# A change to a kernel

A Trainium2 kernel in Tile. Each change is traced through the code before it is run; then its result is given, and at the end why.

## The inputs

From the reference program:

~~~python
D_MODEL = 1024
BATCH = 1
SEQ = 512
DEPTH = 1
HEAD_DIM = 128
HEADS_PER_GROUP = 4
DILATION_GROUPS = ((128, 1), (512, 4), (2048, 16))
N_GROUPS = 3
ATT_WIDTH = HEADS_PER_GROUP * HEAD_DIM
QKV_WIDTH = N_GROUPS * ATT_WIDTH
BAND_BLOCK = 128
LRU_WIDTH = D_MODEL
LRU_BLOCKS = 16
LRU_BLOCK_DIM = LRU_WIDTH // LRU_BLOCKS
CONV_WIDTH = 4
LRU_C = 8.0
N_BRANCHES = 2
NORM_EPS = 1e-6
NEG_INF = -1e30
SPLIT_SIZES = (QKV_WIDTH, QKV_WIDTH, QKV_WIDTH, ATT_WIDTH, LRU_WIDTH, LRU_WIDTH, N_BRANCHES * D_MODEL)
IN_WIDTH = 3 * QKV_WIDTH + ATT_WIDTH + 2 * LRU_WIDTH + N_BRANCHES * D_MODEL
DEPTH_2 = 2
HEAD_DIM_2 = 64
GM_GROUPS = 4
GM_CHUNK = 128
GM_WIDTH = GM_GROUPS * HEAD_DIM_2
DA_HEADS = 4
DA_QK_DIM = HEAD_DIM_2 // 2
DA_V_DIM = HEAD_DIM_2
DA_QK_WIDTH = DA_HEADS * 2 * DA_QK_DIM
DA_WIDTH = DA_HEADS * DA_V_DIM
NSA_HEADS = 8
NSA_KV_GROUPS = 2
NSA_WIDTH = NSA_HEADS * HEAD_DIM_2
NSA_KV_WIDTH = NSA_KV_GROUPS * HEAD_DIM_2
CMP_LEN = 32
CMP_STRIDE = 16
SLC_LEN = 64
def setup_inputs(seed=0):
    out = dict(first_inputs(seed))
    for name, value in second_inputs(seed + 1).items():
        if name != "x":
            out[name + "_2"] = value
    return out
def setup_inputs(seed=0):
    import zlib
    import numpy as np
    out = dict(_drawn_inputs(seed))
    spreads = {}
    factors = {'b_mod': 4.075,
     'g_pre': 3.17,
     'conv_b': 6.705,
     'b_rg': 64.0,
     'b_ig': 52.069,
     'g_post': 3.913,
     'gm_ln_g_2': 8.0,
     'gm_b_s_2': 2.962,
     'da_lambda_2': 8.0,
     'da_sub_g_2': 6.299,
     'nsa_cmp_pe_2': 48.731}
    for name, (base, spread) in spreads.items():
        noise = np.random.default_rng([zlib.crc32(name.encode()), seed]).standard_normal(out[name].shape)
        drawn = base * np.exp(spread * noise) if base else spread * noise
        out[name] = __import__('jax').numpy.asarray(drawn.astype(out[name].dtype))
    for name, factor in factors.items():
        out[name] = (out[name] * factor).astype(out[name].dtype)
    return out
~~~

## The kernel

This version passes the check below. Parts that the changes do not touch are left out, as marked.

~~~python
import math
import numpy as np
import concourse.bass as bass
import concourse.tile as tile
from concourse import mybir
F32 = mybir.dt.float32
F32R = mybir.dt.float32r
AF = mybir.ActivationFunctionType
ALU = mybir.AluOpType
AX = mybir.AxisListType.X
S = 512
D = 1024
NT = 4
KD = 8
# ... lines 15 to 25 left out
PR = {"ln_g": 0, "sub_g": 256, "lam": 320}
# ... lines 27 to 33 left out
NCC = _o
# ... lines 35 to 47 left out
    cc = np.zeros((128, NCC), f)
# ... lines 49 to 76 left out
class TagPool:
    def __init__(self, pool, bufs):
        self.pool, self.bufs = pool, bufs
    def tile(self, shape, dt, name, tag):
        return self.pool.tile(shape, dt, name=name, tag=tag, bufs=self.bufs[tag])
# ... lines 82 to 84 left out
        self.acc, self.last = {}, {}
    def chunk(self, c, hf):
        P, nc = self.P, self.P.nc
        sq = P.q()
        nc.scalar.activation(sq, self.xs[c][:, hf * 256:(hf + 1) * 256], AF.Square)
        if c == 0:
            self.acc[hf] = sq
        elif c < KD - 1:
            nc.gpsimd.tensor_tensor(self.acc[hf], self.acc[hf], sq, op=ALU.add)
        else:
            self.last[hf] = sq
    def rstd(self, hf):
        P, nc = self.P, self.P.nc
        ps = P.att()
# ... lines 99 to 102 left out
        st, r = P.t(2), P.t(2)
        nc.vector.tensor_scalar(st, ps[:, 0:2], 1.0 / D, EPS, op0=ALU.mult, op1=ALU.add)
        nc.gpsimd.tensor_tensor(r, st, P.mhalf.to_broadcast([128, 2]), op=ALU.pow)
# ... lines 106 to 110 left out
        nc.tensor.matmul(bc, P.ones, dg, start=True, stop=True)
        return bc
class NormMod(Norm):
# ... lines 114 to 116 left out
        self.hh, self.hl = [], []
    def finish(self, hf):
        P, nc = self.P, self.P.nc
        bc = self.rstd(hf)
        hs = slice(hf * 256, (hf + 1) * 256)
        for c in range(KD):
            if hf == 0:
                self.hh.append(P.s(F32R))
                self.hl.append(P.s(F32R))
            t = P.q()
            hi, lo = self.hh[c][:, hs], self.hl[c][:, hs]
            nc.vector.scalar_tensor_tensor(t, self.xs[c][:, hs], self.a[:, c:c + 1], bc, op0=ALU.mult, op1=ALU.mult)
            nc.scalar.activation(t, t, AF.Identity, bias=self.b[:, c:c + 1])
            nc.scalar.activation(hi, t, AF.Copy)
            nc.gpsimd.tensor_tensor(lo, t, hi.bitcast(F32), op=ALU.subtract)
class NormPost(Norm):
    def __init__(self, P, outs, gp, nxt):
        super().__init__(P, outs)
        self.gp, self.nxt = gp, nxt
    def finish(self, hf):
        P, nc = self.P, self.P.nc
        bc = self.rstd(hf)
        hs = slice(hf * 256, (hf + 1) * 256)
        for c in range(KD):
            t = P.q()
            nc.vector.scalar_tensor_tensor(t, self.xs[c][:, hs], self.gp[:, c:c + 1], bc, op0=ALU.mult, op1=ALU.mult)
            nc.vector.tensor_add(P.x[c][:, hs], P.x[c][:, hs], t)
            self.nxt.chunk(c, hf)
        self.nxt.finish(hf)
class NormFinal(Norm):
    def __init__(self, P):
        super().__init__(P, P.x)
    def finish(self, hf):
        P, nc = self.P, self.P.nc
        bc = self.rstd(hf)
        hs = slice(hf * 256, (hf + 1) * 256)
        for c in range(KD):
            t = P.q()
            nc.vector.scalar_tensor_tensor(t, self.xs[c][:, hs], P.col("final_g", c), bc, op0=ALU.mult, op1=ALU.mult)
            nc.sync.dma_start(P.out[c * 128:(c + 1) * 128, hs], t)
class Prog:
# ... lines 158 to 164 stand in the diff
        return f"{p}{self.uid}"
    def s(self, dt=F32, shape=(128, 512)):
        return self.sp.tile(list(shape), dt, name=self.nm("s"), tag="s")
    def sm(self, shape=(128, 1280), dt=F32):
        return self.sp.tile(list(shape), dt, name=self.nm("sm"), tag="sm")
    def pT(self, shape=(128, 1280), dt=F32):
        return self.sp.tile(list(shape), dt, name=self.nm("pT"), tag="pT")
    def q(self, dt=F32, shape=(128, 256)):
        return self.sp.tile(list(shape), dt, name=self.nm("q"), tag="q")
    def t(self, n=8):
        return self.tp.tile([128, n], F32, name=self.nm("t"), tag="t")
    def acc(self):
        return self.pa.tile([128, 512], F32, name=self.nm("acc"), tag="acc")
    def att(self):
        return self.pt.tile([128, 512], F32, name=self.nm("att"), tag="att")
# ... lines 180 to 182 left out
    def k(self, name, n, o=0):
        return self.cc[:, CC[name] + o:CC[name] + o + n]
    def evac(self, out, ps):
        self.flip ^= 1
        if self.flip:
            self.nc.scalar.activation(out, ps, AF.Copy)
# ... lines 189 to 194 stand in the diff
    def flush(self):
# ... lines 196 to 212 stand in the diff
            wd = ap.shape[1]
            self.nc.sync.dma_start(raw[:, :, c:c + wd], ap.rearrange("(k p) n -> p k n", p=128))
        return raw
    def split(self, src, hi, lo):
        self.nc.scalar.activation(hi, src, AF.Copy)
        self.nc.vector.tensor_sub(lo, src, hi.bitcast(F32))
    def wsplit(self, src, shape):
        hi = self.wp.tile(shape, F32R, name=self.nm("hi"), tag="hi")
        lo = self.wp.tile(shape, F32R, name=self.nm("lo"), tag="lo")
        h, l = hi, lo
        if len(src.shape) == 4:
            h = hi.rearrange("p k (a b) -> p k a b", a=src.shape[2])
            l = lo.rearrange("p k (a b) -> p k a b", a=src.shape[2])
        self.split(src, h, l)
        return hi, lo
    def mm3(self, ps, hi, lo, xh, xl, kc):
        mm = self.nc.tensor.matmul
        for k in range(kc):
            mm(ps, hi[:, k, :], xh[k], start=(k == 0), stop=False)
        for k in range(kc):
            mm(ps, lo[:, k, :], xh[k], start=False, stop=False)
        for k in range(kc):
            mm(ps, hi[:, k, :], xl[k], start=False, stop=(k == kc - 1))
    def linF(self, pieces, w, kc, xh, xl, cb, view=None):
        raw = self.wload(pieces, kc, w)
        for m in range(w // 128):
            src = raw[:, :, m * 128:(m + 1) * 128] if view is None else view(raw, m)
            hi, lo = self.wsplit(src, [128, kc, 128])
            ps = self.acc()
# ... lines 242 to 269 stand in the diff
        mm = self.nc.tensor.matmul
        done = [(*self.wsplit(src, [128, KD, 128]), self.acc() if n % 2 == 0 else self.att())
                for n, (src, _) in enumerate(tiles)]
        for hf in range(2):
            hs = slice(hf * 256, (hf + 1) * 256)
            for pair in (0, 2):
                for k in range(KD):
                    for hi, lo, ps in done[pair:pair + 2]:
                        mm(ps[:, hs], hi[:, k, :], xh[k][:, hs], start=(k == 0), stop=False)
                        mm(ps[:, hs], lo[:, k, :], xh[k][:, hs], start=False, stop=False)
# ... lines 280 to 311 stand in the diff
                else:
                    nc.vector.scalar_tensor_tensor(st["acc"], raw, cs[:, k:k + 1], st["acc"],
# ... lines 314 to 324 stand in the diff
    def ada_tasks(self, l):
        out = []
        w = self.A["w_ada_2"][l]
        for i in range(9):
            out += self.mod_tasks(w[:, i * D:(i + 1) * D], self.cs[:, 8:16],
                                  self.col("b_ada", l * 72 + i * 8, 8), self.modcol(3 + 9 * l + i))
        return out
    def run(self):
        tc = self.tc
        with tc.tile_pool(name="cst", bufs=1) as self.cp, \
             tc.tile_pool(name="wts", bufs=1) as wp, \
             tc.tile_pool(name="ada", bufs=1) as ap_, \
             tc.tile_pool(name="tiny", bufs=24) as self.tp, \
             tc.tile_pool(name="work", bufs=1) as sp, \
             tc.tile_pool(name="dram", bufs=1, space=bass.MemoryType.DRAM) as dp, \
# ... lines 340 to 346 stand in the diff
            self.block1()
            for l in range(2):
                self.layer(l)
    def setup(self):
# ... lines 351 to 356 stand in the diff
        self.ones = cp.tile([128, 128], F32, name="ones")
        nc.vector.memset(self.ones, 1.0)
        self.mhalf = cp.tile([128, 1], F32, name="mhalf")
        nc.vector.memset(self.mhalf, -0.5)
        self.euler = cp.tile([128, 1], F32, name="euler")
        nc.vector.memset(self.euler, math.e)
        self.cs = cp.tile([128, 16], F32, name="cs")
        t = self.t(16)
        nc.scalar.activation(t, self.col("c", 0, 16), AF.Tanh, scale=0.5)
# ... lines 366 to 381 stand in the diff
        nc, A = self.nc, self.A
        W = A["w_in"][0]
        a = self.der[:, 8:16]
        norm = NormMod(self, self.x, a, self.modcol(0))
        for c in range(KD):
            for hf in range(2):
                norm.chunk(c, hf)
        nc.vector.scalar_tensor_tensor(a, self.modcol(1), 1.0, self.col("g_pre", 0, 8),
                                       op0=ALU.add, op1=ALU.mult)
        for hf in range(2):
            norm.finish(hf)
        hh, hl = norm.hh, norm.hl
        self.mk = [self.s() for _ in range(3)]
        for i in range(3):
            nc.sync.dma_start(self.mk[i], A["cm"][i])
        vt = {}
        oa = []
        sga = {}
        def proj_v(pair):
            for g in range(3):
                vt[g] = [self.s() for _ in range(2)]
                def cb(tb, ps, g=g):
                    nc.scalar.activation(vt[g][tb // 2][:, (tb % 2) * 256:(tb % 2) * 256 + 256], ps, AF.Copy)
# ... lines 405 to 408 left out
        def put(dst):
            return lambda ps: nc.scalar.activation(dst, ps, AF.Copy)
        def proj_qk(j, first=0):
# ... lines 412 to 427 left out
        self.head([(raws[n // 2][:, :, (n % 2) * 128:(n % 2 + 1) * 128], put(qk[n // 2][n % 2]))
                   for n in range(4)], hh, hl)
# ... lines 430 to 432 left out
        for j in range(4):
            self.pipeline(self.units1(j, qk, dict(vt), sga, oa), (0, 2, 3))
# ... lines 435 to 438 left out
                qk = proj_qk(j + 1)
        self.lru_params()
        yh, yl = [], []
        def recurrent(p):
            us, sg = [], []
            self.linF([(0, W[:, 5120 + p * 256:5120 + p * 256 + 256])], 256, KD, hh, hl,
# ... lines 445 to 453 stand in the diff
        recurrent(0)
        oh, ol = [], []
        for j in range(4):
            o2 = (self.sm if j < 3 else self.pT)((128, 2, 512), F32R)
            halved(oa[j], o2[:, 0, :], o2[:, 1, :])
            oh.append(o2[:, 0, :])
            ol.append(o2[:, 1, :])
        mh, ml = [], []
        def gate(store):
            def cb(m, ps):
                t = self.s()
                nc.scalar.activation(t, ps, AF.Tanh, scale=0.5)
                store[m] = t
            return cb
        for p in range(4):
            ts = {}
            self.linF([(0, W[:, 7168 + p * 256:7168 + p * 256 + 256])], 256, KD, hh, hl, gate(ts))
            def cb(m, ps):
                nc.vector.scalar_tensor_tensor(ts[m], ts[m], 1.0, ps, op0=ALU.add, op1=ALU.mult)
                nc.sync.dma_start(self.spill[p * 2 + m], ts[m])
            self.linF([(0, A["w_pa"][0][:, p * 256:p * 256 + 256])], 256, 4, oh, ol, cb)
        for p in range(1, 4):
            recurrent(p)
        tb = {}
# ... lines 478 to 483 stand in the diff
                m1 = self.s()
                nc.sync.dma_start(m1, self.spill[c])
                nc.vector.scalar_tensor_tensor(tb[c], tb[c], 1.0, ps, op0=ALU.add, op1=ALU.mult)
                nc.vector.tensor_add(m1, m1, tb[c])
                hi, lo = self.s(F32R), self.s(F32R)
                halved(m1, hi, lo)
                mh.append(hi)
                ml.append(lo)
            self.linF([(0, A["w_pb"][0][:, p * 256:p * 256 + 256])], 256, KD, yh, yl, cb)
        wo = A["w_o"][0]
        outs = []
        def cbo(m, ps):
            o = self.s()
            nc.scalar.activation(o, ps, AF.Copy)
            outs.append(o)
# ... lines 499 to 504 left out
        self.tail([lambda p=p: self.wload([(0, wo[512:1024, p * 256:p * 256 + 256])], 4, 256) for p in range(4)],
                  mh[4:8], ml[4:8],
                  lambda c, hs, ps: nc.vector.tensor_add(outs[c][:, hs], outs[c][:, hs], ps),
                  NormPost(self, outs, gp, self.h))
    def units1(self, j, qk, v, sga, oa):
        nc = self.nc
        sc = -(128.0 ** -0.5)
        jj = j % 2
        sh = {}
        def unit(i):
# ... lines 515 to 538 left out
            def trans():
                pT = u["pT"] = self.pT()
                for b0 in range(0, nb, 4):
                    b1 = min(b0 + 4, nb)
                    tp = self.att()
# ... lines 544 to 563 left out
    def lru_params(self):
        nc, A = self.nc, self.A
# ... lines 566 to 571 left out
        nc.vector.tensor_scalar(z, y, 2.0, None, op0=ALU.add)
        nc.vector.reciprocal(z, z)
        nc.vector.tensor_mul(z, z, y)
        nc.vector.tensor_mul(z2, z, z)
        nc.vector.tensor_scalar(p, z2, 1.0 / 19, 1.0 / 17, op0=ALU.mult, op1=ALU.add)
        for d in (15, 13, 11, 9, 7, 5, 3, 1):
            nc.vector.tensor_mul(p, p, z2)
            nc.vector.tensor_scalar(p, p, 1.0 / d, None, op0=ALU.add)
        nc.vector.tensor_mul(p, p, z)
        mz = self.t(8)
        nc.vector.tensor_scalar(mz, lam, -1.0, 0.0, op0=ALU.mult, op1=ALU.max)
# ... lines 583 to 588 stand in the diff
        for w in ("w_rg", "w_ig"):
            src = A[w][0].rearrange("(c e) i j -> e i c j", e=2)
            bd = []
            for a in range(2):
                t = self.s(shape=(128, 4, 128))
                nc.gpsimd.memset(t, 0.0)
# ... lines 595 to 597 left out
            self.bd.append(bd)
    def conv(self, c, ps):
        nc = self.nc
        u, y = self.s(), self.s()
        nc.scalar.activation(u, ps, AF.Copy)
        nc.scalar.activation(y, ps, AF.Identity, bias=self.col("conv_b", c), scale=self.col("conv_w", c))
        for j in range(1, 4):
# ... lines 605 to 648 stand in the diff
        md = [self.modcol(3 + 9 * l + 3 * s + j) for j in range(3)]
        der = self.cp.tile([128, 16], F32, name=f"der{i}", tag="dern", bufs=2)
        nc.vector.scalar_tensor_tensor(der[:, 0:8], md[1], 1.0, self.col("norm_g", l * 24 + s * 8, 8),
                                       op0=ALU.add, op1=ALU.mult)
        nc.vector.tensor_scalar(der[:, 8:16], md[2], 1.0 if s == 1 else 0.25, None, op0=ALU.mult)
        nm = NormMod(self, self.x, der[:, 0:8], md[0])
        nm.gate = der[:, 8:16]
        return nm
    def upd(self, gate):
        def f(c, hs, ps):
            x = self.x[c][:, hs]
            self.nc.vector.scalar_tensor_tensor(x, ps, gate[:, c:c + 1], x, op0=ALU.mult, op1=ALU.add)
        return f
    def layer(self, l):
        nc, A = self.nc, self.A
        if l == 0:
            self.bg += self.ada_tasks(1)
        self.pr = self.cp.tile([128, NPR], F32, name=f"pr{l}", tag="pr")
        nc.sync.dma_start(self.pr, A["prow"][l].partition_broadcast(128))
        for s in range(3):
# ... lines 669 to 671 left out
            nxt = self.layer_norm_spec(3 * l + s + 1) if 3 * l + s < 5 else NormFinal(self)
# ... lines 673 to 677 left out
    def ffn(self, l, s, hh, hl, gate, nxt):
        nc, A = self.nc, self.A
        wg, wu, wd = A["ffn_w_gate_2"][l, s], A["ffn_w_up_2"][l, s], A["ffn_w_down_2"][l, s]
        upd = self.upd(gate)
        full = slice(0, S)
        def act(pg, pu, last):
# ... lines 684 to 687 left out
            if last is None:
                hi, lo = self.s(F32R), self.s(F32R)
# ... lines 690 to 694 left out
        for f0, f1 in ((0, 6), (6, 12), (12, 18), (18, 22)):
            aa = []
            for f in range(f0, f1, 2):
# ... lines 698 to 704 left out
                for m in range(2):
                    if f == 0:
                        ps = got[2 * m:2 * m + 2]
                    else:
                        ps = []
                        for r in (rg, ru):
                            hi, lo = self.wsplit(r[:, :, m * 128:(m + 1) * 128], [128, KD, 128])
# ... lines 712 to 729 left out
    def rope(self, ps, hd, cs, out):
# ... lines 731 to 733 left out
        nc.vector.tensor_mul(b, ps, cs[1])
        p2 = self.att()
        nc.tensor.matmul(p2, self.k(f"p{hd}", 128), b, start=True, stop=True)
        nc.vector.tensor_add(out, out, p2)
    def mix(self, l, hh, hl, gate, nxt):
        nc, A = self.nc, self.A
        W = A["w_in_2"][l]
        wo = A["w_out_2"][l]
        lam_init = 0.8 - 0.6 * math.exp(-0.3 * l)
        G = {}
        cs32 = self.rot(1)
        dq, dk, dv = [[self.s(), self.s()] for _ in range(3)]
        r0 = self.wload([(0, W[:, 1792:2048])], KD, 256)
        r1 = self.wload([(0, W[:, 512:768])], KD, 256)
        self.head([(r0[:, :, 0:128], lambda ps: G.update({0: self.im2col(l, 0, ps)})),
                   (r1[:, :, 0:128], lambda ps: self.rope(ps, 32, cs32, dq[0])),
# ... lines 750 to 758 stand in the diff
        nc.gpsimd.memset(vb, 0.0)
        y0 = [self.s() for _ in range(NT)]
        nlam = self.diff_lambda(l, lam_init)
        units = []
# ... lines 763 to 769 stand in the diff
            self.linF([(0, W[:, 2048:2176]), (128, W[:, 2304:2432])], 256, KD, hh, hl,
                      lambda m, ps: self.rope(ps, 64, st["cs"], kt[m]))
        def d_q(jp):
            self.linF([(0, W[:, 1280 + jp * 128:1408 + jp * 128]), (128, W[:, 1536 + jp * 128:1664 + jp * 128])],
# ... lines 774 to 787 stand in the diff
            ps = self.att()
            for tb in range(NT):
                nc.tensor.transpose(ps[:, tb * 128:(tb + 1) * 128], y0[tb][:, c * 128:(c + 1) * 128], self.ident)
            hi, lo = self.s(F32R), self.s(F32R)
            nc.scalar.activation(hi, ps, AF.Copy)
            nc.vector.tensor_sub(lo, ps, hi.bitcast(F32))
            yh.append(hi)
            yl.append(lo)
        upd = self.upd(gate)
# ... lines 797 to 809 stand in the diff
                nc.sync.dma_start(raw[g * 64:(g + 1) * 64, :, :],
# ... lines 811 to 817 stand in the diff
        v = ps.rearrange("p (c j e) -> p e j c", c=32, j=8)
        for e in range(2):
            for g in range(2):
                for h in range(2):
                    self.evac(g4[e * 64:(e + 1) * 64, h * 8:(h + 1) * 8, g, :],
                              v[g * 64:(g + 1) * 64, e, :, h:h + 31])
        gf = g4.rearrange("p j g c -> p j (g c)")
        pe = self.col("pe", (l * 2 + kv) * 16, 16)
        nc.vector.tensor_tensor(gf, gf, pe[:, :, None].to_broadcast([128, 16, 62]), op=ALU.add)
        return gf
    def compress(self, l, kv, gf, kb, vb):
        nc, A = self.nc, self.A
# ... lines 830 to 848 stand in the diff
                nc.tensor.matmul(pk[0:64, 0:62], w2t[:, m, :], hs[:, m, :], start=(m == 0), stop=(m == 1))
            ab = self.s(shape=(64, 2, 62))
            nc.vector.tensor_mul(ab[:, 0, :], pk[0:64, 0:62], self.k("cosc", 62)[0:64])
            nc.vector.tensor_mul(ab[:, 1, :], pk[0:64, 0:62], self.k("sinc", 62)[0:64])
            p2 = self.att()
            nc.tensor.matmul(p2[0:64, 0:62], self.k("p64", 64)[0:64], ab[:, 1, :], start=True, stop=True)
            for g in range(2):
                nc.vector.tensor_add(kb[g * 64:(g + 1) * 64, g * 32:g * 32 + 31],
                                     ab[:, 0, g * 31:(g + 1) * 31], p2[0:64, g * 31:(g + 1) * 31])
        else:
            pv = self.att()
            for g in range(2):
                for m in range(2):
                    nc.tensor.matmul(pv[0:31, g * 64:(g + 1) * 64], hs[:, m, g * 31:(g + 1) * 31], w2t[:, m, :],
                                     start=(m == 0), stop=(m == 1))
            for jj in range(2):
# ... lines 865 to 868 left out
    def nsa_units(self, i, qt, kt, vt, kb, vb, gt, yh, yl):
# ... lines 870 to 957 left out
        pr = self.tp.tile([128, 2, 32], F32, name=self.nm("lf"), tag="lf", bufs=1)
        nc.vector.tensor_tensor(pr, lf[:, :, 0, :], lf[:, :, 1, :], op=ALU.mult)
        s2 = self.t(2)
        nc.vector.tensor_reduce(s2, pr, axis=AX, op=ALU.add)
# ... lines 962 to 967 left out
    def diff_units(self, l, i, dq, dk, dv, nlam, lam_init, y):
# ... lines 969 to 974 left out
        def unit(h):
# ... lines 976 to 995 left out
            def trans():
                tp = self.att()
# ... lines 998 to 1001 left out
            def pv():
# ... lines 1003 to 1007 left out
                    nc.tensor.matmul(o[:, h * 64:(h + 1) * 64], u["pT"][:, b * 128:(b + 1) * 128],
                                     dv[b // 2][:, c:c + 64], start=(b == 0), stop=(b == i))
# ... lines 1010 to 1012 left out
                sq = self.q(shape=(128, 4, 64))
# ... lines 1014 to 1017 left out
                nc.vector.tensor_scalar(ms, ms, f / 64.0, f * EPS, op0=ALU.mult, op1=ALU.add)
                r = self.t(4)
                nc.gpsimd.tensor_tensor(r, ms, self.mhalf.to_broadcast([128, 4]), op=ALU.pow)
                sg = self.pr[:, PR["sub_g"]:PR["sub_g"] + 64][:, None, :]
                t = self.q(shape=(128, 4, 64))
                nc.vector.tensor_tensor(t, o3, r[:, :, None].to_broadcast([128, 4, 64]), op=ALU.mult)
                nc.vector.tensor_tensor(y.rearrange("p (h d) -> p h d", h=4), t, sg.to_broadcast([128, 4, 64]),
                                        op=ALU.mult)
            return [score, trans, pv]
        return [unit(h) for h in range(4)]
    def gelu2(self, ps, out):
        nc = self.nc
        t = self.q()
        nc.scalar.activation(t, ps, AF.Square)
        nc.gpsimd.tensor_scalar(t, t, 0.044715, 1.0, op0=ALU.mult, op1=ALU.add)
# ... lines 1033 to 1045 stand in the diff
        for g in range(4):
            nc.tensor.transpose(tp[:, g * 128:(g + 1) * 128], wr[:, g, :], self.ident)
        ws = self.s(shape=(128, 4, 128))
        nc.vector.tensor_tensor(ws, tp.rearrange("p (g t) -> p g t", g=4),
                                self.k("triu", 128)[:, None, :].to_broadcast([128, 4, 128]), op=ALU.mult)
        hb = self.t(4)
        nc.vector.tensor_scalar(hb, self.col("gm_b_s", l * 4, 4), 0.5, None, op0=ALU.mult)
        lng = self.pr[:, PR["ln_g"]:PR["ln_g"] + 256]
        for a in range(2):
            v3 = v[a].rearrange("p (h d) -> p h d", h=8)
            mu, var, r = self.t(8), self.t(8), self.t(8)
            nc.vector.tensor_reduce(mu, v3, axis=AX, op=ALU.add)
            nc.vector.tensor_scalar(mu, mu, 1.0 / 64, None, op0=ALU.mult)
            nc.vector.tensor_tensor(v3, v3, mu[:, :, None].to_broadcast([128, 8, 64]), op=ALU.subtract)
            sq = self.s(shape=(128, 8, 64))
            nc.scalar.activation(sq, v3, AF.Square)
            nc.vector.tensor_reduce(var, sq, axis=AX, op=ALU.add)
            nc.vector.tensor_scalar(var, var, 4.0 / 64, 16.0 * EPS, op0=ALU.mult, op1=ALU.add)
            nc.gpsimd.tensor_tensor(r, var, self.mhalf.to_broadcast([128, 8]), op=ALU.pow)
            nc.vector.tensor_tensor(v3, v3, r[:, :, None].to_broadcast([128, 8, 64]), op=ALU.mult)
            v2 = v[a].rearrange("p (n f) -> p n f", n=2)
            nc.vector.tensor_tensor(v2, v2, lng[:, None, :].to_broadcast([128, 2, 256]), op=ALU.mult)
            ps = self.att()
            p4 = ps.rearrange("p (n g d) -> p n g d", n=2, g=4)
            v4 = v[a].rearrange("p (n g d) -> p n g d", n=2, g=4)
            for g in range(4):
                nc.tensor.matmul(p4[:, :, g, :], ws[:, g, :], v4[:, :, g, :], start=True, stop=True)
            for n in range(2):
                t = self.q(shape=(128, 4, 64))
                nc.vector.tensor_tensor(t, p4[:, n], hb[:, :, None].to_broadcast([128, 4, 64]), op=ALU.add)
                nc.vector.tensor_mul(y0[a * 2 + n][:, 0:256], t.rearrange("p g d -> p (g d)"),
                                     u[a][:, n * 256:(n + 1) * 256])
# ... lines 1078 to 1082 left out
    I = {k: np.ascontiguousarray(v) for k, v in inputs.items()}
# ... lines 1084 to 1093 left out
    A, arrays = {}, {}
    for k, v in host.items():
        arrays["in_" + k] = v
        A[k] = nc.dram_tensor("in_" + k, v.shape, mybir.dt.from_np(v.dtype), kind="ExternalInput").ap()
# ... lines 1098 to 1102 left out
~~~

## The check

Each version is built for the chip and then run in the instruction-level simulator with its race detector on. The run must end, and the outputs must be finite and agree with the reference within bounds. A version can fail by a data race, a semaphore race, a deadlock, NaN or inf, wrong values, a read of memory that it has not written, or a refusal by the build. The simulator fills memory that was never written with NaN and refuses most reads of bytes that still belong to an earlier tile. Tile gives a tile its slot at its first write; tiles of one tag take their slots in the order in which the code first writes them, while other ready work may be reordered; a deadlock over slots is found when the kernel is built.

## Change 1, to the kernel above

~~~diff
--- before.py
+++ after.py
@@ -158,7 +158,7 @@
     def __init__(self, tc, A, out):
         self.tc, self.nc, self.A, self.out = tc, tc.nc, A, out
         self.uid = 0
-        self.bg = []
+        self.bg, self.fg = [], []
         self.flip = 0
     def nm(self, p):
         self.uid += 1
@@ -189,6 +189,9 @@
         else:
             self.nc.vector.tensor_copy(out, ps)
     def tick(self, n=1):
+        for _ in range(2):
+            if self.fg:
+                self.fg.pop(0)()
         for _ in range(n):
             if self.bg:
                 self.bg.pop(0)()
@@ -196,17 +199,20 @@
         while self.bg:
             self.bg.pop(0)()
     @staticmethod
-    def pipeline(units, offs, dense=(), every=1):
+    def pipeline(units, offs, dense=(), every=1, start=0):
         dense = list(dense)
         for step in range(len(units) + max(offs)):
-            if dense and step % every == 0:
-                dense.pop(0)()
+            if dense and step >= start and step % every == 0:
+                f = dense.pop(0)
+                if f:
+                    f()
             for st, off in enumerate(offs):
                 k = step - off
                 if 0 <= k < len(units):
                     units[k][st]()
         for f in dense:
-            f()
+            if f:
+                f()
     def wload(self, pieces, kc, w):
         raw = self.wp.tile([128, kc, w], F32, name=self.nm("raw"), tag="raw")
         for c, ap in pieces:
@@ -242,28 +248,17 @@
             self.mm3(ps, hi, lo, xh, xl, kc)
             cb(m, ps)
             self.tick()
-    def linT(self, pieces, w, xh, xl, cb, extra=None):
-        nc = self.nc
-        mm = nc.tensor.matmul
+    def linT(self, pieces, w, xh, xl, cb):
+        mm = self.nc.tensor.matmul
         raw = self.wload(pieces, KD, w)
         ws = [self.wsplit(raw[:, 4 * a:4 * a + 4, :], [128, 4, w]) for a in range(2)]
-        we, e = None, 0
-        if extra is not None:
-            e = extra.shape[1]
-            rx, hx, lx = (self.wp.tile([128, KD, e], dt, name=self.nm("wx"), tag=tg)
-                          for dt, tg in ((F32, "rx"), (F32R, "hx"), (F32R, "lx")))
-            nc.sync.dma_start(rx, extra.rearrange("(k p) n -> p k n", p=128))
-            self.split(rx, hx, lx)
-            we = (hx, lx)
         for tb in range(NT):
-            ps = self.acc()[:, 0:w + e]
+            ps = self.acc()[:, 0:w]
             ts = slice(tb * 128, (tb + 1) * 128)
             for i, (x, part) in enumerate(((xh, 0), (xh, 1), (xl, 0))):
                 for k in range(KD):
-                    st, sp = (i == 0 and k == 0), (i == 2 and k == KD - 1)
-                    mm(ps[:, 0:w], x[k][:, ts], ws[k // 4][part][:, k % 4, :], start=st, stop=sp and not e)
-                    if e:
-                        mm(ps[:, w:w + e], x[k][:, ts], we[part][:, k, :], start=False, stop=sp)
+                    mm(ps, x[k][:, ts], ws[k // 4][part][:, k % 4, :], start=(i == 0 and k == 0),
+                       stop=(i == 2 and k == KD - 1))
             cb(tb, ps)
             self.tick()
     def head(self, tiles, xh, xl):
@@ -280,32 +275,42 @@
                         mm(ps[:, hs], hi[:, k, :], xl[k][:, hs], start=False, stop=(k == KD - 1))
         for (_, cb), (_, _, ps) in zip(tiles, done):
             cb(ps)
-    def tail(self, loads, xh, xl, upd, norm):
+    def tail(self, loads, xh, xl, upd, norm, steps=False):
         mm = self.nc.tensor.matmul
-        ws = [self.wsplit(load(), [128, 4, 256]) for load in loads]
+        ws = []
+        def product(c, hf):
+            while len(ws) <= c // 2:
+                ws.append(self.wsplit(loads[len(ws)](), [128, 4, 256]))
+            hs = slice(hf * 256, (hf + 1) * 256)
+            hi, lo = ws[c // 2]
+            cs = slice((c % 2) * 128, (c % 2 + 1) * 128)
+            ps = self.acc()[:, 0:256]
+            for k in range(4):
+                mm(ps, hi[:, k, cs], xh[k][:, hs], start=(k == 0), stop=False)
+            for k in range(4):
+                mm(ps, lo[:, k, cs], xh[k][:, hs], start=False, stop=False)
+            for k in range(4):
+                mm(ps, hi[:, k, cs], xl[k][:, hs], start=False, stop=(k == 3))
+            upd(c, hs, ps)
+            norm.chunk(c, hf)
+            if c == KD - 1:
+                norm.finish(hf)
+        if steps:
+            return [lambda c=c, hf=hf: product(c, hf) for hf in range(2) for c in range(KD)]
         for hf in range(2):
-            hs = slice(hf * 256, (hf + 1) * 256)
             for c in range(KD):
-                hi, lo = ws[c // 2]
-                cs = slice((c % 2) * 128, (c % 2 + 1) * 128)
-                ps = self.acc()[:, 0:256]
-                for k in range(4):
-                    mm(ps, hi[:, k, cs], xh[k][:, hs], start=(k == 0), stop=False)
-                for k in range(4):
-                    mm(ps, lo[:, k, cs], xh[k][:, hs], start=False, stop=False)
-                for k in range(4):
-                    mm(ps, hi[:, k, cs], xl[k][:, hs], start=False, stop=(k == 3))
-                upd(c, hs, ps)
-                norm.chunk(c, hf)
-            norm.finish(hf)
-    def mod_tasks(self, w_ap, cs, bias, dst):
+                product(c, hf)
+    def mod_tasks(self, w_ap, cs, bias, dst, first=False):
         nc = self.nc
         st = {}
         def piece(k):
             def f():
                 if k == 0:
                     st["acc"] = self.ap_.tile([128, 1024], F32, name=self.nm("macc"), tag="macc")
-                raw = self.ap_.tile([128, 1024], F32, name=self.nm("mraw"), tag="mraw")
+                if first:
+                    raw = self.wp.tile([128, 1024], F32, name=self.nm("mraw"), tag=("hi", "lo")[k % 2])
+                else:
+                    raw = self.ap_.tile([128, 1024], F32, name=self.nm("mraw"), tag="mraw")
                 nc.sync.dma_start(raw, w_ap[k * 128:(k + 1) * 128, :])
                 if k == 0:
                     nc.vector.tensor_scalar(st["acc"], raw, cs[:, 0:1], None, op0=ALU.mult)
@@ -314,11 +319,14 @@
                                                    op0=ALU.mult, op1=ALU.add)
             return f
         def fin():
-            ps = self.att()
-            for c in range(KD):
-                nc.tensor.matmul(ps[:, c:c + 1], st["acc"][:, c * 128:(c + 1) * 128],
-                                 self.ones[:, 0:1], start=True, stop=True)
-            nc.vector.tensor_add(dst, ps[:, 0:KD], bias)
+            for a in range(2):
+                ps = self.att()
+                for c in range(4):
+                    o = a * 512 + c * 128
+                    nc.tensor.transpose(ps[:, c * 128:(c + 1) * 128], st["acc"][:, o:o + 128], self.ident)
+                nc.vector.tensor_reduce(dst[:, a * 4:a * 4 + 4], ps.rearrange("p (c k) -> p c k", c=4), axis=AX,
+                                        op=ALU.add)
+            nc.vector.tensor_add(dst, dst, bias)
         return [piece(k) for k in range(KD)] + [fin]
     def modcol(self, i):
         return self.mod[:, i * 8:(i + 1) * 8]
@@ -340,7 +348,7 @@
              tc.tile_pool(name="pacc", bufs=2, space=bass.MemoryType.PSUM) as self.pa, \
              tc.tile_pool(name="patt", bufs=6, space=bass.MemoryType.PSUM) as self.pt:
             self.sp = TagPool(sp, {"s": 40, "q": 8, "sm": 3, "pT": 2})
-            self.wp = TagPool(wp, {"raw": 2, "hi": 4, "lo": 4, "rx": 1, "hx": 1, "lx": 1})
+            self.wp = TagPool(wp, {"raw": 2, "hi": 4, "lo": 4})
             self.ap_ = TagPool(ap_, {"macc": 1, "mraw": 2})
             self.spill = [dp.tile([128, 512], F32, name=f"spill{c}") for c in range(KD)]
             self.setup()
@@ -351,6 +359,9 @@
         nc, A, cp = self.nc, self.A, self.cp
         self.pc = cp.tile([128, NPC], F32, name="pc")
         nc.sync.dma_start(self.pc, A["pcol"])
+        self.cc = cp.tile([128, NCC], F32, name="cc")
+        nc.sync.dma_start(self.cc, A["cc"])
+        self.ident = self.k("ident", 128)
         self.x = [cp.tile([128, 512], F32, name=f"x{c}") for c in range(KD)]
         for c in range(KD):
             nc.sync.dma_start(self.x[c], A["xT"][c * 128:(c + 1) * 128, :])
@@ -366,16 +377,13 @@
         nc.vector.tensor_scalar(t, t, 1.0, 0.5, op0=ALU.add, op1=ALU.mult)
         nc.vector.tensor_mul(self.cs, t, self.col("c", 0, 16))
         self.mod = cp.tile([128, 21 * 8], F32, name="mod")
-        self.der = cp.tile([128, 24], F32, name="der")
+        self.der = cp.tile([128, 32], F32, name="der")
         w = A["w_mod"][0]
         def mtask(i):
             return self.mod_tasks(w[:, i * D:(i + 1) * D], self.cs[:, 0:8], self.col("b_mod", i * 8, 8),
-                                  self.modcol(i))
+                                  self.modcol(i), i < 2)
         self.bg += mtask(1) + mtask(0)
         self.flush()
-        self.cc = cp.tile([128, NCC], F32, name="cc")
-        nc.sync.dma_start(self.cc, A["cc"])
-        self.ident = self.k("ident", 128)
         self.bg += mtask(2)
         self.bg += self.ada_tasks(0)
     def block1(self):
@@ -445,9 +453,7 @@
                       lambda m, ps: us.append(self.conv(p * 2 + m, ps)))
             self.linF([(0, W[:, 6144 + p * 256:6144 + p * 256 + 256])], 256, KD, hh, hl,
                       lambda m, ps: sg.append(tsilu(ps)))
-            for hi, lo in self.lru(p, us, sg):
-                yh.append(hi)
-                yl.append(lo)
+            self.fg += self.lru(p, us, sg, yh, yl)
         def halved(src, hi, lo):
             nc.scalar.activation(hi, src, AF.Copy, scale=0.5)
             nc.vector.scalar_tensor_tensor(lo, src, 0.5, hi.bitcast(F32), op0=ALU.mult, op1=ALU.subtract)
@@ -478,6 +484,8 @@
         for p in range(4):
             self.linF([(0, W[:, 8192 + p * 256:8192 + p * 256 + 256])], 256, KD, hh, hl,
                       lambda m, ps: gate(tb)(p * 2 + m, ps))
+        while self.fg:
+            self.fg.pop(0)()
         for p in range(4):
             def cb(m, ps):
                 c = p * 2 + m
@@ -583,6 +591,8 @@
         nc.vector.scalar_tensor_tensor(p, p, 2.0, mz, op0=ALU.mult, op1=ALU.add)
         self.sp2 = self.der[:, 0:8]
         nc.vector.tensor_scalar(self.sp2, p, 2.0, None, op0=ALU.mult)
+        self.sp4 = self.der[:, 24:32]
+        nc.vector.tensor_scalar(self.sp4, p, -4.0, None, op0=ALU.mult)
         self.hb = self.cp.tile([128, 16], F32, name="hb")
         nc.vector.tensor_scalar(self.hb, self.col("b_rg", 0, 16), 0.5, None, op0=ALU.mult)
         self.bd = []
@@ -605,44 +615,53 @@
             nc.vector.scalar_tensor_tensor(y[:, j:], u[:, 0:S - j], self.col("conv_w", j * 8 + c), y[:, j:],
                                            op0=ALU.mult, op1=ALU.add)
         return y
-    def lru(self, p, us, sg):
+    def lru(self, p, us, sg, yh, yl):
         nc = self.nc
-        s2 = self.sm((128, 2, 512))
-        sq = self.pT((128, 2, 512))
-        tis = []
-        for m in range(2):
+        st = [{}, {}]
+        pair = {}
+        def gates(m):
             c = p * 2 + m
+            d = st[m]
+            if m == 0:
+                pair["s2"] = self.sm((128, 2, 512))
             pr, pi = self.att(), self.att()
             nc.tensor.matmul(pr, self.bd[0][c], us[m], start=True, stop=True)
             nc.tensor.matmul(pi, self.bd[1][c], us[m], start=True, stop=True)
-            tr, ti = s2[:, m, :], self.s()
+            tr, ti, ex = pair["s2"][:, m, :], self.s(), self.s()
             nc.scalar.activation(tr, pr, AF.Tanh, bias=self.hb[:, c:c + 1], scale=0.5)
             nc.scalar.activation(ti, pi, AF.Tanh, bias=self.hb[:, 8 + c:9 + c], scale=0.5)
+            nc.scalar.activation(ex, tr, AF.Exp, bias=self.sp4[:, c:c + 1], scale=self.sp4[:, c:c + 1])
             nc.scalar.activation(tr, tr, AF.Tanh, bias=self.sp2[:, c:c + 1], scale=self.sp2[:, c:c + 1])
-            tis.append(ti)
-        nc.scalar.activation(sq, s2, AF.Sqrt)
-        res = []
-        for m in range(2):
-            q, a = self.s(), self.s()
-            nc.gpsimd.tensor_scalar(q, s2[:, m, :], 1.0, 1.0, op0=ALU.add, op1=ALU.mult)
-            nc.vector.reciprocal(q, q)
-            nc.gpsimd.tensor_scalar(a, q, 2.0, -1.0, op0=ALU.mult, op1=ALU.add)
-            xin = tis[m]
+            nc.gpsimd.tensor_scalar(ex, ex, 1.0, 1.0, op0=ALU.add, op1=ALU.mult)
+            d["ti"], d["q"] = ti, self.s()
+            nc.vector.scalar_tensor_tensor(d["q"], tr, 1.0, ex, op0=ALU.add, op1=ALU.mult)
+            nc.vector.scalar_tensor_tensor(d["q"], d["q"], 4.0, ex, op0=ALU.subtract, op1=ALU.mult)
+            d["a"] = ex
+            nc.gpsimd.tensor_scalar(ex, d["q"], -0.5, -1.0, op0=ALU.mult, op1=ALU.add)
+        def root():
+            pair["sq"] = self.pT((128, 2, 512))
+            nc.scalar.activation(pair["sq"], pair["s2"], AF.Sqrt)
+        def scan(m):
+            d = st[m]
+            xin, q = d["ti"], d["q"]
             nc.vector.scalar_tensor_tensor(xin, xin, 1.0, us[m], op0=ALU.add, op1=ALU.mult)
-            nc.vector.tensor_mul(q, q, sq[:, m, :])
+            nc.gpsimd.tensor_tensor(q, q, pair["sq"][:, m, :], op=ALU.mult)
             nc.vector.tensor_mul(xin, xin, q)
-            h = q
-            nc.vector.tensor_tensor_scan(h, a, xin, 0.0, op0=ALU.mult, op1=ALU.add)
-            nc.vector.tensor_mul(h, h, sg[m])
+            nc.vector.tensor_tensor_scan(q, d["a"], xin, 0.0, op0=ALU.mult, op1=ALU.add)
+            nc.gpsimd.tensor_tensor(q, q, sg[m], op=ALU.mult)
+        def out(m):
+            h = st[m]["q"]
             if p * 2 + m in (2, 3, 4):
                 h2 = (self.sm if p == 1 else self.pT)((128, 2, 512), F32R)
                 hi, lo = h2[:, 0, :], h2[:, 1, :]
             else:
                 hi, lo = self.s(F32R), self.s(F32R)
-            nc.scalar.activation(hi, h, AF.Copy, scale=0.5)
-            nc.vector.scalar_tensor_tensor(lo, h, 0.5, hi.bitcast(F32), op0=ALU.mult, op1=ALU.subtract)
-            res.append((hi, lo))
-        return res
+            nc.scalar.activation(hi, h, AF.Copy, scale=-0.125)
+            nc.vector.scalar_tensor_tensor(lo, h, -0.125, hi.bitcast(F32), op0=ALU.mult, op1=ALU.subtract)
+            yh.append(hi)
+            yl.append(lo)
+        return [lambda: gates(0), lambda: gates(1), root, lambda: scan(0), lambda: scan(1), lambda: out(0),
+                lambda: out(1)]
     def layer_norm_spec(self, i):
         nc = self.nc
         l, s = divmod(i, 3)
@@ -750,9 +769,17 @@
                    (r0[:, :, 128:256], lambda ps: G.update({1: self.im2col(l, 1, ps)})),
                    (r1[:, :, 128:256], lambda ps: self.rope(ps, 32, cs32, dq[1]))], hh, hl)
         self.linF([(0, W[:, 768:1024])], 256, KD, hh, hl, lambda m, ps: self.rope(ps, 32, cs32, dk[m]))
-        self.linT([(0, W[:, 1024:1280])], 256, hh, hl,
-                  lambda tb, ps: nc.scalar.activation(dv[tb // 2][:, (tb % 2) * 256:(tb % 2) * 256 + 256], ps,
-                                                      AF.Copy))
+        gt = self.cp.tile([128, NT, 24], F32, name=f"gt{l}", tag="gt")
+        def lin_t(o, part, cb):
+            def both(tb, ps):
+                cb(tb, ps[:, 0:256])
+                nc.scalar.activation(gt[:, tb, part * 6:part * 6 + 6], ps[:, 256:262], AF.Tanh, scale=0.5)
+            self.linT([(128 * j, W[:, o[j]:o[j] + 128]) for j in range(2)] +
+                      [(256, W[:, 2560 + part * 6:2566 + part * 6])], 262, hh, hl, both)
+        def put(dst):
+            return lambda tb, ps: nc.scalar.activation(dst[tb // 2][:, (tb % 2) * 256:(tb % 2) * 256 + 256], ps,
+                                                       AF.Copy)
+        lin_t((1024, 1152), 0, put(dv))
         kb = self.cp.tile([128, 64], F32, name=f"kb{l}", tag="kb")
         vb = self.cp.tile([128, 256], F32, name=f"vb{l}", tag="vb")
         nc.gpsimd.memset(kb, 0.0)
@@ -763,7 +790,6 @@
         for i in range(NT):
             units += self.diff_units(l, i, dq, dk, dv, nlam, lam_init, y0[i][:, 256:512])
         kt, vt, qt = [self.s(), self.s()], [self.s(), self.s()], [self.s() for _ in range(4)]
-        gt = self.cp.tile([128, NT, 24], F32, name=f"gt{l}", tag="gt")
         st = {}
         def d_k():
             st["cs"] = self.rot(0)
@@ -774,14 +800,10 @@
                       256, KD, hh, hl, lambda m, ps: self.rope(ps, 64, st["cs"], qt[jp * 2 + m]),
                       view=lambda raw, m: raw.rearrange("p k (g j d) -> p k j g d", g=2, j=2)[:, :, m])
         def d_v():
-            def cbv(tb, ps):
-                nc.scalar.activation(vt[tb // 2][:, (tb % 2) * 256:(tb % 2) * 256 + 256], ps[:, 0:256], AF.Copy)
-                nc.scalar.activation(gt[:, tb, :], ps[:, 256:280], AF.Tanh, scale=0.5)
-            self.linT([(0, W[:, 2176:2304]), (128, W[:, 2432:2560])], 256, hh, hl, cbv,
-                      extra=W[:, 2560:2584])
+            lin_t((2176, 2432), 3, put(vt))
             nc.vector.tensor_scalar(gt, gt, 1.0, 0.5, op0=ALU.add, op1=ALU.mult)
         dense = [lambda: self.compress(l, 0, G[0], kb, vb), lambda: self.compress(l, 1, G[1], kb, vb),
-                 lambda: self.gmlp(l, W, hh, hl, y0), d_k, d_v, lambda: d_q(0), lambda: d_q(1)]
+                 lambda: self.gmlp(l, lin_t, y0), d_k, d_v, lambda: d_q(0), lambda: d_q(1)]
         self.pipeline(units, (0, 2, 3), dense, 2)
         yh, yl = [], []
         for c in range(4):
@@ -797,13 +819,6 @@
         for j in range(4):
             yh.append(self.s(F32R))
             yl.append(self.s(F32R))
-        units = []
-        for i in (3, 2, 1, 0):
-            units += self.nsa_units(i, qt, kt, vt, kb, vb, gt, yh[4:8], yl[4:8])
-        def d_out(p):
-            self.linF([(0, wo[0:512, p * 256:(p + 1) * 256])], 256, 4, yh[0:4], yl[0:4],
-                      lambda m, ps: upd(p * 2 + m, slice(0, S), ps))
-        self.pipeline(units, (0, 1), [lambda p=p: d_out(p) for p in range(4)], 4)
         def wload2(p):
             raw = self.wp.tile([128, 4, 256], F32, name=self.nm("raw"), tag="raw")
             for g in range(2):
@@ -811,7 +826,17 @@
                                   wo[512 + g * 256:768 + g * 256, p * 256:(p + 1) * 256]
                                   .rearrange("(j d) n -> d j n", j=4))
             return raw
-        self.tail([lambda p=p: wload2(p) for p in range(4)], yh[4:8], yl[4:8], upd, nxt)
+        def d_out(p):
+            self.linF([(0, wo[0:512, p * 256:(p + 1) * 256])], 256, 4, yh[0:4], yl[0:4],
+                      lambda m, ps: upd(p * 2 + m, slice(0, S), ps))
+        units = []
+        for i in (1, 0, 2, 3):
+            units += self.nsa_units(i, qt, kt, vt, kb, vb, gt, yh[4:8], yl[4:8])
+        last = self.tail([lambda p=p: wload2(p) for p in range(4)], yh[4:8], yl[4:8], upd, nxt, steps=True)
+        dense = [lambda p=p: d_out(p) for p in range(4)]
+        self.pipeline(units, (0, 1), dense + [None] * 7 + last[0:8], 1, start=3)
+        for f in last[8:]:
+            f()
     def im2col(self, l, kv, ps):
         nc = self.nc
         g4 = self.sm((128, 16, 2, 31))
@@ -830,19 +855,20 @@
         w1, w2 = A["nsa_cmp_w1_2"][l, kv], A["nsa_cmp_w2_2"][l, kv]
         w2t = self.cp.tile([128, 2, 64], F32, name=f"w2{l}{kv}", tag=f"w2{kv}")
         nc.sync.dma_start(w2t, w2.rearrange("(m p) n -> p m n", p=128))
-        ph = [self.att(), self.att()]
+        ph = self.att()[0:62, 0:256]
         for a in range(2):
             raw = self.wload([(0, w1[a * 1024:(a + 1) * 1024, :])], KD, 256)
             for k in range(KD):
                 jj = a * 8 + k
-                for m in range(2):
-                    nc.tensor.matmul(ph[m][:, 0:62], raw[:, k, m * 128:(m + 1) * 128], gf[:, jj, :],
-                                     start=(jj == 0), stop=(jj == 15))
-        hs = self.s(shape=(128, 2, 62))
+                nc.tensor.matmul(ph, gf[:, jj, :], raw[:, k, :], start=(jj == 0), stop=(jj == 15))
+        h = self.q(shape=(62, 256))
+        nc.scalar.activation(h, ph, AF.Tanh, scale=0.5)
+        nc.vector.scalar_tensor_tensor(h, h, 1.0, ph, op0=ALU.add, op1=ALU.mult)
+        tp = self.att()
         for m in range(2):
-            nc.scalar.activation(hs[:, m, :], ph[m][:, 0:62], AF.Tanh, scale=0.5)
-            nc.vector.scalar_tensor_tensor(hs[:, m, :], hs[:, m, :], 1.0, ph[m][:, 0:62], op0=ALU.add,
-                                           op1=ALU.mult)
+            nc.tensor.transpose(tp[:, m * 62:(m + 1) * 62], h[:, m * 128:(m + 1) * 128], self.ident[0:62, 0:62])
+        hs = self.q(shape=(128, 2, 62))
+        nc.vector.tensor_copy(hs, tp[:, 0:124].rearrange("p (m c) -> p m c", m=2))
         if kv == 0:
             pk = self.att()
             for m in range(2):
@@ -1033,13 +1059,13 @@
         nc.vector.tensor_mul(t, t, ps)
         nc.scalar.activation(t, t, AF.Tanh, scale=math.sqrt(2.0 / math.pi))
         nc.vector.scalar_tensor_tensor(out, t, 1.0, ps, op0=ALU.add, op1=ALU.mult)
-    def gmlp(self, l, W, hh, hl, y0):
+    def gmlp(self, l, lin_t, y0):
         nc, A = self.nc, self.A
         u = [self.s(), self.s()]
         v = [self.s(), self.s()]
-        for dst, o in ((v, 256), (u, 0)):
-            self.linT([(0, W[:, o:o + 256])], 256, hh, hl,
-                      lambda tb, ps: self.gelu2(ps, dst[tb // 2][:, (tb % 2) * 256:(tb % 2) * 256 + 256]))
+        for dst, o, part in ((v, 256, 1), (u, 0, 2)):
+            lin_t((o, o + 128), part,
+                  lambda tb, ps: self.gelu2(ps, dst[tb // 2][:, (tb % 2) * 256:(tb % 2) * 256 + 256]))
         wr = self.s(shape=(128, 4, 128))
         nc.sync.dma_start(wr, A["gm_w_s_2"][l].rearrange("g t s -> t g s"))
         tp = self.att()
~~~

### Trace

1. The hunks in order.
   - `__init__` and `tick`: a list `self.fg` is added. Each tick pops up to two fg tasks, then bg tasks.
   - `pipeline`: `start` and `None` entries.
   - `linT`: `extra` is gone, along with the tags rx, hx and lx.
   - `tail`: a `product` closure with lazy `wsplit`, tags raw/hi/lo/acc.
   - `mod_tasks`: `mraw` goes into tags hi/lo when `first`; `fin` uses PE transposes and a reduce (att).
   - `run` and `setup`: the wp tags change, cc is loaded earlier, `der` is 32 wide.
   - `block1`: lru becomes seven fg tasks, drained before the w_pb loop.
   - `lru_params`: `sp4` in `der[:, 24:32]`.
   - `lru`: the tasks gates, root, scan and out, with tags sm, pT, s, att.
   - `mix`: `gt` earlier, `lin_t` with w = 262, tail steps placed in the pipeline.
   - `compress`: operands swapped, q tiles, transposes.
   - `gmlp`: takes `lin_t`.

2. `pipeline`, at the nsa call: the dense list is 4 d_out + 7 None + 8 steps, with start=3. A `None` is skipped by `if f:`. The remaining 8 steps follow in `for f in last[8:]`. All 16 are issued once. `ws` fills in order c // 2 = 0..3 and holds 4 hi and 4 lo slots. During hf = 0, wsplits from other linF calls have already been traced (d_out comes first), so the four pairs fit.
   The steps for hf = 0 read columns 0..255 of yh[4:8], token blocks 0 and 1. The units now run in the order 1, 0, 2, 3, which finishes those blocks first. The unit count is in omitted lines, so the exact step is not checkable here.

3. `linT`: ps is `acc()[:, 0:262]`, which is 1048 bytes inside a 2 KiB bank. One matmul writes all 262 columns, with start at i=0,k=0 and stop at i=2,k=7. The raw slot grows from 8192 to 8384 bytes (two slots, +384), and hi/lo from 4096 to 4192 (eight slots, +768). The removed rx/hx/lx held 8*24*4 = 768 bytes each, 2304 in all. Space does not grow there. `part` takes 0, 1, 2, 3, so 2560+part*6 covers 2560..2583, and `gt` is fully written before the tensor_scalar at the end of `d_v`. Closed.

4. `mod_tasks`: `first` holds for i = 0, 1. The tiles [128, 1024] F32 are 4096 bytes and fit hi/lo slots. In `fin`, `self.ident` must exist. The cc load and `self.ident = self.k("ident", 128)` now precede `self.flush()`. Transposing each 128 block puts the column index on partitions, and the reduce over k gives [128, 4] for each half. That equals the old ones-matmul. Each att bank is fully written by four transposes before it is read. Closed.

5. `lru` arithmetic. With x = 2p(1+tr), T = tanh(x) and ex = exp(-2x), E = 1+ex. The first q is (1+T)E, and the second is ((1+T)E-4)E, which is -4 times a Newton step on 1/(1+T) from E/2. Then a = -0.5q-1 = 2/(1+T)-1, as before. The output scale -0.125 is 0.5 times -1/4. `scan` keeps the factor q linear. Values close. `sp4` uses `p` after the same `p` that feeds `sp2`, and it is written before `gates` is traced.

6. `compress`: `ph` is [62, 256], from gf (62 columns) as stationary and raw as moving. `h` is a q tile of 256 columns. The transposes give [128, 62] each, and columns 0..123 are written before the copy reads 0:124. Identity [0:62, 0:62] matches the 62 partitions. Closed.

7. Slots for tag sm (3) and pT (2) in block1. Before the change, `recurrent(0)` ran lru at once: its `s2` and `sq` were written and last read before the loop that builds `oh`. Now `recurrent(0)` only does `self.fg += self.lru(p, us, sg, yh, yl)`. Its two linF calls tick while fg is still empty, because the append comes after them. The next lines are
   `o2 = (self.sm if j < 3 else self.pT)((128, 2, 512), F32R)` for j = 0..3.
   So oh[0], oh[1], oh[2] take sm slots 1, 2, 3 and oh[3] takes one pT slot.

8. How long are those alive? `self.linF([(0, A["w_pa"][0]...)], 256, 4, oh, ol, cb)` runs for p = 0..3, and each matmul set reads all four. The last read is at p = 3, so no sm slot is free until then.

9. When is `s2` written? In the loop p = 0, the first call `linF(... gate(ts))` does m = 0: matmuls, cb writes ts[0], `self.tick()`. That tick pops two fg tasks, gates(0) and gates(1). gates(0) does `pair["s2"] = self.sm((128, 2, 512))` and its first write is `activation(tr, pr, AF.Tanh...)`. This is the fourth live sm tile. It needs the slot of oh[0], released only after the w_pa matmuls of p = 3, which are traced later. Nothing between step 7 and this tick drains fg; the only drain is `while self.fg:` before the w_pb loop.

10. Can the scheduler avoid this by running the w_pa work early, as other ready work may be reordered? `ex` (tag s) is first written by `activation(ex, tr, AF.Exp...)`, which reads `tr`, so it waits for the s2 slot. The next s tiles in code order come after it: `d["q"]`, those of gates(1), then at m = 1 the gate callback's `t = self.s()`, which becomes ts[1]. First writes within a tag keep code order, so ts[1] cannot be written.
    The acc bank of gate m = 1 is then not read out and stays held. w_pa p = 0, m = 0 can use the other acc bank, because ts[0] exists. w_pa m = 1 needs ts[1] in `scalar_tensor_tensor(ts[m], ts[m], 1.0, ps...)`. With `pacc` bufs=2 both banks are then held, and no further acc tile gets a slot. The p = 3 matmuls never run, oh[0] is never released, and s2 never gets a slot. The cycle is closed.

11. Would one of the earlier sm tiles be spare? Tiles of block1 before oh (units1 and others) can only be released ahead of it; the tag has `"sm": 3` and three oh tiles are live at once whatever came before. Each tile takes a whole slot of the tag even though its 4096 bytes are less than 5120. So no spare slot exists.

12. The pT side, briefly: root's `sq` could take the second pT slot, so it adds no cycle of its own. The later recurrent(1..3) run after w_pa p = 3, when oh is dead, and would not have this problem. No operand was seen that the build would refuse earlier: GpSimd instructions in `lru` touch only SBUF tiles, and PSUM pools stay at 2 + 6 banks.

13. Weighing: the deferred lru of pair 0 asks for a fourth sm tile while three oh tiles stay live until later code. The sm, s and acc orders together leave no schedule around it, so this is certain and met when slots are assigned at build. The remaining hunks close or rest on omitted lines. The forecast is a deadlock over slots, found when the kernel is built.

Verdict before the run: it deadlocks (chance of passing: 4 in 100).

### Result

The version deadlocked.

~~~text
DeadlockException: Deadlock detected!
Tile kb1_17339 (needed by I-17341, InstMemset from kernel.py::785) is waiting for a slot of tag 'kb' of pool 'cst' (bufs=1); all of that tag's slots are held by kb0_8895.
Tile vb1_17340 (needed by I-17342, InstMemset from kernel.py::786) is waiting for a slot of tag 'vb' of pool 'cst' (bufs=1); all of that tag's slots are held by vb0_8896.
Tile pr1_14278 (needed by I-14279, InstDMACopy from kernel.py::686) is waiting for a slot of tag 'pr' of pool 'cst' (bufs=1); all of that tag's slots are held by pr0_5546.
Tile w210_17364 (needed by I-17365, InstDMACopy from kernel.py::857) is waiting for a slot of tag 'w20' of pool 'cst' (bufs=1); all of that tag's slots are held by w200_8920.
Tile w211_17437 (needed by I-17438, InstDMACopy from kernel.py::857) is waiting for a slot of tag 'w21' of pool 'cst' (bufs=1); all of that tag's slots are held by w201_8993.
Tile sm563_3118 (needed by I-3125, InstActivation from kernel.py::631) is waiting for a slot of tag 'sm' of pool 'work' (bufs=3); all of that tag's slots are held by sm554_3073, sm555_3076, sm556_3079.
Tile acc599_3269 (needed by I-3270, InstMatmult from kernel.py::237) is waiting for a slot of tag 'acc' of pool 'pacc' (bufs=2); all of that tag's slots are held by acc577_3156, acc592_3241.
Tile hi617_3381 (needed by I-3383, InstActivation from kernel.py::223) is waiting for a slot of tag 'hi' of pool 'wts' (bufs=4); all of that tag's slots are held by hi597_3265, hi602_3299, hi608_3335, hi612_3357.
Tile raw638_3506 (needed by I-3507, InstDMACopy from kernel.py::220) is waiting for a slot of tag 'raw' of pool 'wts' (bufs=2); all of that tag's slots are held by raw616_3379, raw627_3449.
Tile mraw800_4387 (needed by I-4388, InstDMACopy from kernel.py::314) is waiting for a slot of tag 'mraw' of pool 'ada' (bufs=2); all of that tag's slots are held by mraw785_4304, mraw793_4349.
[cut]
~~~

## Trying a fix

Steps 7 to 10 found it: sm563_3118 is `pair["s2"]` of gates(0), barred by sm554, sm555 and sm556, the first three `oh` tiles; acc599_3269 shows the jammed banks. Pair 0 has to finish before `oh` exists; pairs 1 to 3 can stay deferred. The message is cut.

~~~diff
--- before.py
+++ after.py
@@ -459,4 +459,6 @@
             nc.vector.scalar_tensor_tensor(lo, src, 0.5, hi.bitcast(F32), op0=ALU.mult, op1=ALU.subtract)
         recurrent(0)
+        while self.fg:
+            self.fg.pop(0)()
         oh, ol = [], []
         for j in range(4):
~~~

Pair 0 again writes and last reads its `sm` and `pT` tiles before the three `oh` tiles take `sm`. Pairs 1 to 3 start after the last w_pa read, one pair at a time, and the printed `s` tiles peak near 38 of 40. The main risk is hidden: the tail steps from pipeline step 14 need token blocks 0 and 1 finished, and the unit count is left out. Chance of passing: 77 in 100.

The patched version passed the check.

The pass confirms the order of the drain and that the three `sm` slots suffice; the patched version was not run on a chip. The patch cures the fault and gives up the deferral of pair 0 past the gate and `w_pa` products. "Pair 0 has to finish before `oh` exists" is too strong: running only `gates(0)`, `gates(1)` and `root` there would already end the use of `s2`; that smaller drain was not run. That token blocks 0 and 1 are finished by pipeline step 14 rests on left-out lines; the pass bears it out only as far as this check goes.

## Why change 1 failed

The deciding rules are that a tile takes its slot at its first write and that tiles of one tag are first written in code order; both are stated with the check. Before the change `recurrent(0)` ran the whole of lru at once, so the last read of `s2` stood in the code before the first write of any `oh` tile. The drain after `recurrent(0)` restores that order for pair 0.

On a chip. The build stops while the instructions are being ordered, so no program exists and nothing reaches a chip.

The trace in hindsight. The forecast was right, and steps 7 to 10 decided it. The byte sums in step 3 (384, 768 and 2304) and the algebra in step 5 recompute. Step 2 rested on left-out lines for the unit count. The patched version keeps the printed lru arithmetic, `lin_t`, `compress` and the pipelined tail, so its pass settles those doubts as far as this check goes. Step 12 named no second fault, and none showed once pair 0 was drained early; with that drain `sq` of pair 0 no longer shares `pT` with `oh[3]`, so the pass does not test that step's count.

To carry over. When work that used to run at once is deferred into a queue drained by later ticks, list the tiles live at each tick that runs it, for each tag it writes. Either a slot must be left, or the work that releases one must not need a tile, of this or any other tag, whose first write has to wait for the deferred work. Here the release of an `oh` tile needed `ts[1]`, which stood behind the deferred tiles in the order of tag `s`.
